# A change to a kernel

A Trainium2 kernel in Tile for eight cores. Each change is traced through the code before it is run; then its result is given, and at the end why.

## The inputs

From the reference program:

~~~python
D_MODEL = 1024
BATCH = 1
SEQ = 1024
DEPTH = 2
N_A_LAYERS = DEPTH // 2
N_B_LAYERS = DEPTH - N_A_LAYERS
MLSTM_HEADS = 8
MLSTM_QK_DIM = D_MODEL // 2 // MLSTM_HEADS
MLSTM_V_DIM = D_MODEL // MLSTM_HEADS
MLSTM_CHUNK = 64
MLSTM_SPLITS = [MLSTM_HEADS * MLSTM_QK_DIM, MLSTM_HEADS * MLSTM_QK_DIM, MLSTM_HEADS * MLSTM_V_DIM,
                MLSTM_HEADS * MLSTM_V_DIM, MLSTM_HEADS, MLSTM_HEADS]
MLSTM_IN = sum(MLSTM_SPLITS)
FOX_HEADS = 16
FOX_HEAD_DIM = D_MODEL // FOX_HEADS
FOX_BLOCK = 128
D_FF = 2816
CONV_WIDTH = 3
EPS = 1e-6
kernel_name = 'hybrid_mlstm_fox_yoco_trunk'
_drawn_inputs = setup_float32
def setup_float32(seed: int = 0) -> dict:
    key = jax.random.key(0)
    ks = jax.random.split(key, 24)
    D, H = D_MODEL, MLSTM_HEADS
    f32 = jnp.float32
    def nrm(k, shape, scale):
        return jax.random.normal(k, shape, f32) * scale
    def gain(k, shape):
        return 1.0 + 0.05 * jax.random.normal(k, shape, f32)
    x = jax.random.normal(ks[0], (BATCH, SEQ, D), f32)
    norm_mix_pre = gain(ks[1], (DEPTH, D))
    norm_mix_post = gain(ks[2], (DEPTH, D))
    norm_ffn_pre = gain(ks[3], (DEPTH, D))
    norm_ffn_post = gain(ks[4], (DEPTH, D))
    mlstm_w_in = nrm(ks[5], (N_A_LAYERS, D, MLSTM_IN), D ** -0.5)
    mlstm_b_gate = jnp.concatenate([
        nrm(ks[6], (N_A_LAYERS, H), 0.1),
        jax.random.uniform(ks[7], (N_A_LAYERS, H), f32, minval=3.0, maxval=6.0)], axis=-1)
    mlstm_norm = gain(ks[8], (N_A_LAYERS, H * MLSTM_V_DIM))
    mlstm_w_out = nrm(ks[9], (N_A_LAYERS, H * MLSTM_V_DIM, D), (H * MLSTM_V_DIM) ** -0.5)
    kv_norm = gain(ks[10], (D,))
    kv_w = nrm(ks[11], (D, 2 * D + FOX_HEADS), D ** -0.5)
    kv_b_f = jax.random.uniform(ks[12], (FOX_HEADS,), f32, minval=1.0, maxval=6.0)
    fox_w_qg = nrm(ks[13], (N_B_LAYERS, D, 2 * D), D ** -0.5)
    fox_w_out = nrm(ks[14], (N_B_LAYERS, D, D), D ** -0.5)
    ffn_w_up = nrm(ks[15], (DEPTH, D, 2 * D_FF), D ** -0.5)
    ffn_conv_w = nrm(ks[16], (DEPTH, CONV_WIDTH, 2 * D_FF), CONV_WIDTH ** -0.5)
    ffn_conv_b = nrm(ks[17], (DEPTH, 2 * D_FF), 0.02)
    ffn_w_down = nrm(ks[18], (DEPTH, D_FF, D), D_FF ** -0.5)
    return {'x': x, 'norm_mix_pre': norm_mix_pre, 'norm_mix_post': norm_mix_post,
            'norm_ffn_pre': norm_ffn_pre, 'norm_ffn_post': norm_ffn_post,
            'mlstm_w_in': mlstm_w_in, 'mlstm_b_gate': mlstm_b_gate, 'mlstm_norm': mlstm_norm,
            'mlstm_w_out': mlstm_w_out, 'kv_norm': kv_norm, 'kv_w': kv_w, 'kv_b_f': kv_b_f,
            'fox_w_qg': fox_w_qg, 'fox_w_out': fox_w_out, 'ffn_w_up': ffn_w_up,
            'ffn_conv_w': ffn_conv_w, 'ffn_conv_b': ffn_conv_b, 'ffn_w_down': ffn_w_down}
def setup_float32(seed=0):
    import zlib
    import numpy as np
    out = dict(_drawn_inputs(seed))
    spreads = {}
    factors = {}
    for name, (base, spread) in spreads.items():
        noise = np.random.default_rng([zlib.crc32(name.encode()), seed]).standard_normal(out[name].shape)
        drawn = base * np.exp(spread * noise) if base else spread * noise
        out[name] = __import__('jax').numpy.asarray(drawn.astype(out[name].dtype))
    for name, factor in factors.items():
        out[name] = (out[name] * factor).astype(out[name].dtype)
    return out
def setup_inputs():
    return {k: jnp.asarray(v).astype(jnp.bfloat16) for k, v in setup_float32(0).items()}
~~~

## The kernel

This version passes the check below. Parts that the changes do not touch are left out, as marked.

~~~python
from contextlib import ExitStack
from concourse import bass, mybir
F32 = mybir.dt.float32
BF = mybir.dt.bfloat16
ACT = mybir.ActivationFunctionType
ALU = mybir.AluOpType
AX = mybir.AxisListType
G8 = [list(range(8))]
# ... lines 9 to 15 stand in the diff
    return {"x": (None, c8, None), "mlstm_norm": (None, c8)}
def kernel(tc, ins, outs):
    nc = tc.nc
    pid = nc.partition_id()
    V, A, P, T, Y = nc.vector, nc.scalar, nc.gpsimd, nc.tensor, nc.sync
    sync_dep = mybir.DependencyInfo(mybir.DependencyClass.Sync, mybir.DependencyReason.DATA)
    with ExitStack() as es:
        cst = es.enter_context(tc.sbuf_pool(name="cst", bufs=1))
        wts = es.enter_context(tc.sbuf_pool(name="wts", bufs=1))
        reg = es.enter_context(tc.sbuf_pool(name="reg", bufs=1))
        rg2 = es.enter_context(tc.sbuf_pool(name="rg2", bufs=1))
        act = es.enter_context(tc.sbuf_pool(name="act", bufs=1))
        tmp = es.enter_context(tc.sbuf_pool(name="tmp", bufs=2))
        sml = es.enter_context(tc.sbuf_pool(name="sml", bufs=2))
        es.enter_context(tc.manual_schedule())
        mmp = es.enter_context(tc.psum_pool(name="mmp", bufs=3))
        tpp = es.enter_context(tc.psum_pool(name="tpp", bufs=2))
        def mm_tile(name):
            return mmp.tile([128, 1024], F32, name=name, tag="mm")
        def tp_tile(shape, dt, name):
            return tpp.tile(shape, dt, name=name, tag="tp")
        def rtile(shape, dt, name, off):
            return reg.tile(shape, dt, name=name, tag=name, offset=off)
        def r2tile(shape, dt, name, off):
            return rg2.tile(shape, dt, name=name, tag=name, offset=off)
        def after(inst, *deps):
            for d in deps:
                if d is not None:
                    tc.add_manual_dep(inst.ins, d.ins.name, sync_dep, reason="dma_gate")
            return inst
        A.preload_act_table_set("natural_log_exp_and_others")
        x_sb = cst.tile([128, D], BF, name="x_sb")
        Y.dma_start(out=x_sb[:], in_=ins["x"][0])
        nrow = cst.tile([40, 128], BF, name="nrow")
        A.dma_start(out=nrow[0:16, :], in_=ins["norm_mix_pre"].rearrange("l (k p) -> (l k) p", p=128))
        win = wts.tile([128, 8, 386], BF, name="win", tag="wqk")
        w_in = ins["mlstm_w_in"][0].rearrange("(k p) c -> p k c", p=128)
        Y.dma_start(out=win[:, :, 256:384], in_=w_in[:, :, bass.ds(pid * 128 + 1024, 128)])
        Y.dma_start(out=win[:, :, 384:385], in_=w_in[:, :, bass.ds(pid + 3072, 1)])
        Y.dma_start(out=win[:, :, 385:386], in_=w_in[:, :, bass.ds(pid + 3080, 1)])
        Y.dma_start(out=win[:, :, 0:64], in_=w_in[:, :, bass.ds(pid * 64, 64)])
        Y.dma_start(out=win[:, :, 64:128], in_=w_in[:, :, bass.ds(pid * 64 + 512, 64)])
        Y.dma_start(out=nrow[16:32, :], in_=ins["norm_ffn_pre"].rearrange("l (k p) -> (l k) p", p=128))
        Y.dma_start(out=nrow[32:40, :], in_=ins["kv_norm"].rearrange("(k p) -> k p", p=128))
        bgb = cst.tile([128, 16], BF, name="bgb")
        Y.dma_start(out=bgb[:], in_=ins["mlstm_b_gate"][0:1, :].partition_broadcast(128))
        mnw = cst.tile([128, 128], BF, name="mnw")
        Y.dma_start(out=mnw[:], in_=ins["mlstm_norm"][0:1, :].partition_broadcast(128))
        ones = cst.tile([128, 128], F32, name="ones")
        V.memset(ones[:], 1.0)
        idf = cst.tile([128, 128], F32, name="idf")
        P.affine_select(idf[:], ones[:], pattern=[[-1, 128]], compare_op=ALU.is_equal, fill=0.0, base=0, channel_multiplier=1)
        idb = cst.tile([128, 128], BF, name="idb")
        V.tensor_copy(idb[:], idf[:])
        mhalf = cst.tile([128, 8], F32, name="mhalf")
        V.memset(mhalf[:], -0.5)
        def rstd(src, name):
            r = sml.tile([128, src.shape[-1]], F32, name=name)
            P.tensor_tensor(r[:], src, mhalf[:, 0 : src.shape[-1]], ALU.pow)
            return r
# ... lines 76 to 82 left out
        def junk():
            return tmp.tile([128, 1024], BF, name="jk", tag="jk", bufs=1)
        def warm(n):
            w = tp_tile([128, 512], F32, "warm")
            for _ in range(n):
                T.matmul(w[:], idb[:], x_sb[:, 0:512], start=True, stop=True)
        def stats(proj, wb, name, xres=None):
# ... lines 90 to 92 left out
            yw = act.tile([128, D], BF, name=name + "yw", tag="yw")
            for q, (c, n) in enumerate(SEGS):
                sl = slice(c, c + n)
# ... lines 96 to 105 left out
                j = tmp.tile([128, 512], BF, name="jv", tag="jv", bufs=1)
# ... lines 107 to 111 left out
        def turned(xb, dB, yw=None, dA=None):
            hps = [tp_tile([128, 4, 128], F32, "hps") for _ in range(2)]
            for kt in range(8):
                sl = slice(kt * 128, kt * 128 + 128)
                o = hps[kt // 4][:, kt % 4, :]
                T.matmul(o, xb[:, sl], dB[:], start=True, stop=yw is None)
                if yw is not None:
                    T.matmul(o, yw[:, sl], dA[:], start=False, stop=True)
            return hps
        def post(proj, xres, xb, s0, wb, name):
            yw, sm = stats(proj, wb, name, xres)
            warm(12)
            r = rstd(sm[:, 0:1], "r1")
            u = sml.tile([128, 1], F32, name="u")
            V.scalar_tensor_tensor(u[:], sm[:, 1:2], r[:], sm[:, 2:3], ALU.mult, ALU.add)
            s1 = sml.tile([128, 1], F32, name="s1")
            V.scalar_tensor_tensor(s1[:], u[:], r[:], s0, ALU.mult, ALU.add)
            t1 = sml.tile([128, 1], F32, name="t1")
            V.tensor_scalar(t1[:], s1[:], 0.0, EPS, ALU.max, ALU.add)
            r2 = rstd(t1[:], "r2")
            dB = diag(r2[:], "dB")
            dA = diag(r[:], "dA", r2[:])
            return r, yw, s1, turned(xb, dB, yw, dA)
        def update(r, yw, xres, name):
            x1 = xres if name != "a" else act.tile([128, D], F32, name=name + "x", tag="xr")
            x1b = act.tile([128, D], BF, name=name + "xb", tag="xb")
            V.scalar_tensor_tensor(x1[:], yw[:], r[:], xres[:], ALU.mult, ALU.add)
            A.copy(x1b[:], x1[:])
            return x1, x1b
        def gather(hps, wcol):
            halls = [rtile([128, 8, 256], BF, f"hall{p}", p * 4096) for p in range(4)]
            srcs = [r2tile([128, 256], BF, f"hs{p}", 512 * p) for p in range(4)]
            if wcol is None:
                for p in range(2):
                    A.copy(srcs[p][:], hps[0][:, 2 * p : 2 * p + 2, :])
                    V.tensor_copy(srcs[2 + p][:], hps[1][:, 2 * p : 2 * p + 2, :])
            else:
                for p in range(2):
                    for q in range(2):
                        kt = 2 * p + q
                        A.activation(
                            srcs[p][:, q * 128 : q * 128 + 128], hps[0][:, kt, :], ACT.Copy, scale=ncol[:, wcol + kt : wcol + kt + 1]
                        )
                    V.tensor_tensor(
                        srcs[2 + p][:].rearrange("p (k t) -> p k t", k=2),
                        hps[1][:, 2 * p : 2 * p + 2, :],
                        ncol[:, wcol + 4 + 2 * p : wcol + 6 + 2 * p].unsqueeze(2).broadcast_to([128, 2, 128]),
                        ALU.mult,
                    )
            with tc.collective(replica_groups=G8, shared_outs=[h[:] for h in halls], sems=4) as cc:
                incs = []
                for p in range(4):
                    incs.append(
                        cc.remote_dma_broadcast_einops(halls[p][:], srcs[p][:], remote_sem=cc.sems[p], repeat="R p f -> S p R f")
                    )
                for p in range(4):
                    cc.wait_inc(cc.sems[p], incs[p], acquire=[halls[p][:]])
            return halls
        def hrhs(halls, kt, hf):
            o = (kt % 2) * 128
            return halls[kt // 2][:, 4 * hf : 4 * hf + 4, o : o + 128]
        def hlhs(halls, kt, r):
            o = (kt % 2) * 128
            return halls[kt // 2][:, r, o : o + 128]
        def a2a(dst, src):
# ... lines 177 to 188 stand in the diff
            az = sml.tile([128, n], F32, name=name + "az")
            V.scalar_tensor_tensor(az[:], z, -1.0, z, ALU.mult, ALU.min)
            e = sml.tile([128, n], F32, name=name + "e")
            A.activation(e[:], az[:], ACT.Exp)
            A.activation(e[:], e[:], ACT.Ln, bias=ones[:, 0:1])
            lf = sml.tile([128, n], F32, name=name + "lf")
            V.scalar_tensor_tensor(lf[:], z, 0.0, e[:], ALU.min, ALU.subtract)
            return lf
        def cumsum(lf, nh, name):
            n = nh * 8
            cs = tp_tile([128, 2 * n], F32, name + "cs")
            T.matmul(cs[:, 0:n], utri[:], lf, start=True, stop=True)
            T.matmul(cs[:, n : 2 * n], ones[:], lf, start=True, stop=True)
            inc = sml.tile([128, nh, 9], F32, name=name + "inc")
            V.memset(inc[:, :, 0:1], 0.0)
            for h in range(nh):
                V.tensor_tensor_scan(inc[:, h, 1:9], ones[:, 0:8], cs[:, n + 8 * h : n + 8 * h + 8], 0.0, ALU.mult, ALU.add)
            F = sml.tile([128, nh, 8], F32, name=name + "F")
            V.tensor_tensor(F[:], cs[:, 0:n].rearrange("p (h b) -> p h b", b=8), inc[:, :, 0:8], ALU.add)
# ... lines 208 to 220 left out
        j = junk()
        ss = sml.tile([128, 2], F32, name="ss")
        A.activation(j[:, 0:512], x_sb[:, 0:512], ACT.Square, scale=1.0 / 32, accum_out=ss[:, 0:1])
        jv = tmp.tile([128, 512], BF, name="jv", tag="jv", bufs=1)
        V.tensor_tensor_reduce(jv[:], x_sb[:, 512:1024], x_sb[:, 512:1024], 1.0 / D, 0.0, ALU.mult, ALU.add, ss[:, 1:2])
        t0e = sml.tile([128, 1], F32, name="t1")
        V.tensor_scalar(t0e[:], ss[:, 0:1], ss[:, 1:2], EPS, ALU.add, ALU.add)
        r0 = rstd(t0e[:], "r2")
        s0 = cst.tile([128, 1], F32, name="s0")
        V.tensor_add(s0[:], ss[:, 0:1], ss[:, 1:2])
        tpn = tp_tile([128, 40], BF, "tpn")
        T.transpose(tpn[:, 0:16], nrow[0:16, :], idb[:16, :16])
        ncol = cst.tile([128, 40], F32, name="ncol")
        V.tensor_copy(ncol[:, 0:16], tpn[:, 0:16])
        warm(6)
        dB = diag(r0[:], "dB")
        hps = turned(x_sb, dB)
        H = gather(hps, 0)
        warm(8)
        utri = cst.tile([128, 128], F32, name="utri")
        P.affine_select(utri[:], ones[:], pattern=[[1, 128]], compare_op=ALU.is_ge, fill=0.0, base=0, channel_multiplier=-1)
        mkp = cst.tile([128, 128], F32, name="mkp")
        V.tensor_scalar(mkp[:], utri[:], NEG, -NEG, ALU.mult, ALU.add)
        mktb = cst.tile([128, 128], BF, name="mktb")
        V.tensor_scalar(mktb[:], mkp[:], -1.0, None, ALU.mult)
        mkrb = cst.tile([128, 128], BF, name="mkrb")
        zer = rtile([128, 128], F32, "zer", 36864)
        V.memset(zer[:], 0.0)
        P.affine_select(mkrb[:], zer[:], pattern=[[-1, 128]], compare_op=ALU.is_ge, fill=NEG, base=0, channel_multiplier=1)
        sel24 = cst.tile([24, 8, 128], BF, name="sel24")
        P.affine_select(sel24[:], ones[:24, :].unsqueeze(1).broadcast_to([24, 8, 128]), pattern=[[-1, 8], [0, 128]], compare_op=ALU.is_equal, fill=0.0, base=0, channel_multiplier=1)
        sel24b = rtile([24, 8, 128], BF, "sel24b", 32768)
        for m in (8, 16):
            P.affine_select(sel24b[:], ones[:24, :].unsqueeze(1).broadcast_to([24, 8, 128]), pattern=[[-1, 8], [0, 128]], compare_op=ALU.is_equal, fill=0.0, base=-m, channel_multiplier=1)
            P.tensor_tensor(sel24[:], sel24[:], sel24b[:], ALU.add)
        vps = [mm_tile("vps0"), mm_tile("vps1")]
        qk = mm_tile("qkps")
        first_mm = None
        for kt in range(8):
# ... lines 260 to 266 stand in the diff
        wo = [wts.tile([128, 8, D], BF, name="wo0", tag="wo")]
        def load_wo(t, src, *dep):
            sv = src.rearrange("(r p) d -> p r d", p=128)
            for q in range(4):
                after(Y.dma_start(out=t[:, 2 * q : 2 * q + 2, :], in_=sv[:, 2 * q : 2 * q + 2, :]), *dep)
        def load_up(l, c, *dep):
            w = wts.tile([128, 8, 512], BF, name=f"wup{l}_{c}", tag=f"wup{c}")
            src = ins["ffn_w_up"][l].rearrange("(k p) c -> p k c", p=128)
            for gv in range(2):
                c0 = gv * 2816 + c * 256
                after(Y.dma_start(out=w[:, :, gv * 256 : gv * 256 + 256], in_=src[:, :, c0 : c0 + 256]), *dep)
            return w
        def load_down(l, c, *dep):
            w = rtile([128, 2, D], BF, f"wdn{l}_{c}", c * 4096)
            src = ins["ffn_w_down"][l].rearrange("(f p) d -> p f d", p=128)
            after(Y.dma_start(out=w[:], in_=src[:, 2 * c : 2 * c + 2, :]), *dep)
            return w
        wpost = []
        def load_wpost(nm, l, *dep):
# ... lines 286 to 337 stand in the diff
        for b in range(8):
            T.matmul(abc[:, b * 128 : b * 128 + 128], sel24[:, b, :], aT[:], start=True, stop=True)
        Mb = rtile([128, D], F32, "Mb", 16384)
        for hf in range(2):
            sl = slice(hf * 512, hf * 512 + 512)
# ... lines 343 to 373 stand in the diff
        enm = act.tile([128, 8], F32, name="enm")
        def st_unit(hf, pi):
            ps = mm_tile("stp")
            dx = rtile([128, D], BF, f"dx{pi % 2}", 28672 + 2048 * (pi % 2))
            pt = rtile([128, D], BF, f"pt{hf}{pi}", 32768 + 2048 * (2 * hf + pi))
            o = 0
            for i in PAIRS[hf][pi]:
                t0, w = piece(i, hf)
                T.matmul(ps[:, o : o + w], kT[:, 128 * i : 128 * i + 128], qT[:, t0 : t0 + w], start=True, stop=True)
                A.activation(dx[:, o : o + w], Mb[:, t0 : t0 + w], ACT.Exp, bias=ac[:, i : i + 1], scale=-1.0)
                if 128 * i >= 512 * hf:
                    dd = dx[:, o : o + 128]
                    P.affine_select(dd, dd, pattern=[[1, 128]], compare_op=ALU.is_ge, fill=0.0, base=0, channel_multiplier=-1)
                where[hf][i] = (pt, o, t0)
                o += w
            V.tensor_tensor(pt[:, 0:o], ps[:, 0:o], dx[:, 0:o], ALU.mult)
        def exp_neg_m():
            mcp = tp_tile([128, 8], F32, "mcp")
            for b in range(8):
                T.matmul(mcp[:, b : b + 1], Mb[:, b * 128 : b * 128 + 128], idf[:, 0:1], start=True, stop=True)
            mt = sml.tile([128, 8], F32, name="mt")
            V.tensor_tensor(mt[:], Ff[:, 0, :], mcp[:], ALU.add)
            A.activation(enm[:], mt[:], ACT.Exp, scale=-1.0)
        def num(hf):
            nps = mm_tile("nps")
            for jj in range(4):
                jb = 4 * hf + jj
                for i in range(jb + 1):
                    pt, o, t0 = where[hf][i]
# ... lines 403 to 440 stand in the diff
        hal = act.tile([128, 9, 16], BF, name="hal")
        V.memset(hal[:, 0:1, :], 0.0)
        def ffn(hps, l, wcol, name, mid, upd):
            hb = act.tile([128, 8, 2], BF, name=name + "hb", tag="hb")
            for g in range(2):
                V.tensor_tensor(
                    hb[:, 4 * g : 4 * g + 4, :],
                    hps[g][:, :, 126:128],
                    ncol[:, wcol + 4 * g : wcol + 4 * g + 4].unsqueeze(2).broadcast_to([128, 4, 2]),
                    ALU.mult,
                )
            with tc.collective(replica_groups=G8, shared_outs=[hal[:, 1:9, :]], sems=1) as cc:
                n = cc.remote_dma_broadcast_einops(
# ... lines 454 to 457 left out
            V.tensor_tensor(
                hT[:, 4:8, 2:130], hps[1][:], ncol[:, wcol + 4 : wcol + 8].unsqueeze(2).broadcast_to([128, 4, 128]), ALU.mult
            )
            for kt in range(4):
                A.activation(hT[:, kt, 2:130], hps[0][:, kt, :], ACT.Copy, scale=ncol[:, wcol + kt : wcol + kt + 1])
            res = upd()
            halo = V.tensor_copy(hT[:, :, 0:2], hal[:, bass.ds(pid, 1), :].rearrange("p o (k t) -> p (o k) t", t=2))
            mid(halo)
            gall = r2tile([128, 22, 128], BF, name + "g", 0)
            def gate(c, ys):
                gl = tmp.tile([128, 2, 128], F32, name="gl", tag="gl")
                A.activation(gl[:], ys[0][:], ACT.Gelu_apprx_tanh)
                (V if c == NCH - 1 else P).tensor_tensor(gall[:, 2 * c : 2 * c + 2, :], gl[:], ys[1][:], ALU.mult)
            prev = None
            for c in range(NCH):
                u = mm_tile("up")
                w = wup[l][c]
                for gv in range(2):
                    for q in range(2):
                        o = gv * 512 + q * 256
                        for kt in range(8):
                            T.matmul(
                                u[:, o : o + 130], w[:, kt, gv * 256 + q * 128 : gv * 256 + q * 128 + 128], hT[:, kt, :], start=kt == 0, stop=kt == 7
                            )
                ys = [tmp.tile([128, 2, 128], F32, name=f"cy{gv}", tag=f"cy{gv}") for gv in range(2)]
                for gv in range(2):
                    y = ys[gv]
                    us = tmp.tile([128, 2, 130], F32, name=f"us{gv}", tag=f"us{gv}")
                    A.copy(us[:], u[:, gv * 512 : gv * 512 + 512].rearrange("p (q c) -> p q c", c=256)[:, :, 0:130])
                    for q in range(2):
                        ft = gv * 22 + 2 * c + q
                        w0, w1, w2, wb = (cw[l][:, j, ft : ft + 1] for j in range(4))
                        if gv == 0:
                            A.activation(y[:, q, :], us[:, q, 2:130], ACT.Identity, bias=wb, scale=w2)
                        else:
                            (V if c == NCH - 1 else P).tensor_scalar(y[:, q, :], us[:, q, 2:130], w2, wb, ALU.mult, ALU.add)
                    for q in range(2):
                        ft = gv * 22 + 2 * c + q
                        w0, w1, w2, wb = (cw[l][:, j, ft : ft + 1] for j in range(4))
                        V.scalar_tensor_tensor(y[:, q, :], us[:, q, 1:129], w1, y[:, q, :], ALU.mult, ALU.add)
                    for q in range(2):
                        ft = gv * 22 + 2 * c + q
                        w0, w1, w2, wb = (cw[l][:, j, ft : ft + 1] for j in range(4))
                        V.scalar_tensor_tensor(y[:, q, :], us[:, q, 0:128], w0, y[:, q, :], ALU.mult, ALU.add)
# ... lines 502 to 505 left out
            A.preload_act_table_set("natural_log_exp_and_others")
            def seg(q):
                c, n = SEGS[q]
                y2 = mm_tile("ydn")
                for f in range(22):
                    T.matmul(y2[:, 0:n], gall[:, f, :], wdn[l][f // 2][:, f % 2, c : c + n], start=f == 0, stop=f == 21)
                return y2[:, 0:n]
            return seg, res
        wdn = []
        def mid0(halo):
            wup[0] += [load_up(0, c, halo) for c in range(7, NCH)]
            wdn.append([load_down(0, c, halo) for c in range(NCH)])
            wo.append(wts.tile([128, 8, D], BF, name="wo1", tag="wo"))
            load_wpost("norm_mix_post", 1)
            load_wo(wo[1], ins["fox_w_out"][0], halo)
        def mid1(halo):
# ... lines 522 to 531 stand in the diff
        first_mm = None
        for kt in range(8):
# ... lines 534 to 540 stand in the diff
        va2 = r2tile([128, 8, 2, 66], BF, "va2", 4096)
        V.memset(va2[:, :, :, 64:65], 2.0)
        bfxf = cst.tile([128, 2], F32, name="bfxf")
        V.tensor_copy(bfxf[:], bfx[:])
        c6 = act.tile([128, 8, 2, 32], BF, name="c6")
        V.memset(c6[:], 0.0)
        c6v = c6[:].rearrange("p b h c -> p h b c")
# ... lines 548 to 560 stand in the diff
            P.memset(kTh[h][64:96, :], 0.0)
            P.memset(kTh[h][64:65, :], 1.0)
# ... lines 563 to 603 stand in the diff
                jb = 4 * hf + jj
                ps = mm_tile("s1")
                w = 128 * jb + 128
                for c0 in range(0, w, 512):
                    cn = min(512, w - c0)
                    last = c0 + cn == w
                    T.matmul(
                        ps[:, c0 : c0 + cn], qTh[h][hf][:, 128 * jj : 128 * jj + 128], kTh[h][:, c0 : c0 + cn], start=True, stop=not last
                    )
                    if last:
                        T.matmul(ps[:, w - 128 : w], idb[:], mkrb[:], start=False, stop=True)
                V.tensor_reduce(mx[:, jj : jj + 1], ps[:, 0:w], AX.X, ALU.max)
            def rows():
                nmb = sml.tile([128, 4], BF, name="nmb")
                V.tensor_scalar(nmb[:], mx[:], -1.0, None, ALU.mult)
                mr = tp_tile([128, 512], F32, "mr")
                for jj in range(4):
                    T.matmul(mr[64:65, jj * 128 : jj * 128 + 128], nmb[:, jj : jj + 1], idb[:], start=True, stop=True)
                A.copy(qTh[h][hf][64:65, :], mr[64:65, :])
            return [lambda jj=jj: block(jj) for jj in range(4)], rows
        og = [tmp.tile([128, 4, 128], BF, name=f"og{hf}", tag="ho") for hf in range(2)]
        ogT = r2tile([128, 8, 128], BF, "ogT", 0)
        where2 = {}
        def pass2(h, hf):
            def pair(pi):
                ps = mm_tile("s2")
                pt = rtile([128, D], BF, f"pf{h}{pi}", 24576 + 2048 * (4 * h + pi))
                o = 0
                for i in PAIRS[hf][pi]:
                    t0, w = piece(i, hf)
                    dg = 128 * i >= 512 * hf
                    T.matmul(ps[:, o : o + w], kTh[h][:, 128 * i : 128 * i + 128], qTh[h][hf][:, t0 - 512 * hf : t0 - 512 * hf + w], start=True, stop=not dg)
                    if dg:
                        T.matmul(ps[:, o : o + 128], idb[:], mktb[:], start=False, stop=True)
                    where2[h, hf, i] = (pt, o, t0)
                    o += w
                A.activation(pt[:, 0:o], ps[:, 0:o], ACT.Exp)
            return [lambda pi=pi: pair(pi) for pi in range(len(PAIRS[hf]))]
        def pv(h, hf):
            op = tp_tile([128, 4, 66], F32, "op")
            for jj in range(4):
                jb = 4 * hf + jj
                for i in range(jb + 1):
                    pt, o, t0 = where2[h, hf, i]
                    c = o + 128 * jb - t0
                    T.matmul(op[:, jj, 0:65], pt[:, c : c + 128], va2[:, i, h, 0:65], start=i == 0, stop=i == jb)
            rs = sml.tile([128, 4], F32, name="rs")
            V.reciprocal(rs[:], op[:, :, 64])
            for jj in range(4):
                V.scalar_tensor_tensor(
                    og[hf][:, jj, h * 64 : h * 64 + 64], op[:, jj, 0:64], rs[:, jj : jj + 1], sg[:, 4 * hf + jj, h * 64 : h * 64 + 64], ALU.mult, ALU.mult
                )
        def turn(hf):
            tpt = tp_tile([128, 512], BF, "ogt")
            for jj in range(4):
                T.transpose(tpt[:, jj * 128 : jj * 128 + 128], og[hf][:, jj, :], idb[:])
# ... lines 660 to 666 stand in the diff
        for step in order:
            step()
        A.preload_act_table_set("gelu_apprx_tanh_and_others")
        ogA = r2tile([128, 8, 128], BF, "ogA", 2048)
        a2a(ogA[:], ogT[:])
        warm(8)
        r, yw, s3, hps = post(out_proj(ogA, wo[1]), x2, x2b, s2[:], wpost[2], "c")
        y3, (x3, _) = ffn(hps, 1, 24, "f1", mid1, lambda: update(r, yw, x2, "c"))
        yw, sm = stats(y3, wpost[3], "l")
        r = rstd(sm[:, 0:1], "r1")
        outv = outs[0][0].rearrange("(r p) f -> p r f", p=128)
        fins = [rtile([128, 8, 512], BF, f"fin{p}", 8192 * p) for p in range(2)]
        xo = act.tile([128, D], BF, name="xo", tag="xb")
        for p in range(2):
            sl = slice(p * 512, p * 512 + 512)
            V.scalar_tensor_tensor(xo[:, sl], yw[:, sl], r[:], x3[:, sl], ALU.mult, ALU.add)
# ... lines 683 to 691 left out
        for p in range(2):
            Y.dma_start(out=outv[:, :, p * 512 : p * 512 + 512], in_=fins[p][:])
~~~

## The check

Each version is built for the chip and then run in the instruction-level simulator with its race detector on. The run must end, and the outputs must be finite and agree with the reference within bounds. A version can fail by a data race, a semaphore race, a deadlock, NaN or inf, wrong values, a read of memory that it has not written, or a refusal by the build. The simulator fills memory that was never written with NaN and refuses most reads of bytes that still belong to an earlier tile. Tile gives a tile its slot at its first write; tiles of one tag take their slots in the order in which the code first writes them, while other ready work may be reordered; a deadlock over slots is found when the kernel is built.

## Change 1, to the kernel above

~~~diff
--- before.py
+++ after.py
@@ -9,7 +9,7 @@
 EPS = 1e-6
 D = 1024
 NEG = -1.0e30
-SEGS = ((0, 512), (512, 256), (768, 256))
+SEGS = ((0, 512), (512, 384), (896, 128))
 NCH = 11
 def input_shard_spec():
     c8 = ("core_a", "core_b", "hbm")
@@ -177,12 +177,14 @@
             with tc.collective(replica_groups=G8, shared_outs=[dst], sems=1) as cc:
                 n = cc.remote_dma_broadcast_einops(dst, src, remote_sem=cc.sems[0], rearrange="R p S f -> S p R f")
                 cc.wait_inc(cc.sems[0], n, acquire=[dst])
-        def out_proj(mixA, wo):
+        def out_proj(mixA, wo, then=None):
             def seg(q):
                 c, n = SEGS[q]
                 y = mm_tile("yo")
                 for r in range(8):
-                    T.matmul(y[:, 0:n], mixA[:, r, :], wo[:, r, c : c + n], start=r == 0, stop=r == 7)
+                    m = T.matmul(y[:, 0:n], mixA[:, r, :], wo[:, r, c : c + n], start=r == 0, stop=r == 7)
+                if q == 0 and then:
+                    then(m)
                 return y[:, 0:n]
             return seg
         def log_sigmoid(z, n, name):
@@ -260,7 +262,7 @@
             for r in range(8):
                 c0 = (r % 4) * 256
                 m = T.matmul(vps[r // 4][:, c0 : c0 + 130], hlhs(H, kt, r), win[:, kt, 256:386], start=kt == 0 and c0 % 512 == 0, stop=kt == 7 and c0 % 512 > 0)
-                first_mm = m if kt == 6 and r == 0 else first_mm
+                first_mm = first_mm or m
             for hf in range(2):
                 T.matmul(qk[:, hf * 512 : hf * 512 + 512], win[:, kt, 0:128], hrhs(H, kt, hf), start=kt == 0, stop=kt == 7)
         after(Y.dma_start(out=win[:, :, 128:256], in_=w_in[:, :, bass.ds(pid * 128 + 2048, 128)]), first_mm)
@@ -286,52 +288,62 @@
             t = cst.tile([128, D], BF, name=f"{nm}{l}", tag="wpost", bufs=2)
             after(Y.dma_start(out=t[:], in_=ins[nm][l : l + 1, :].partition_broadcast(128)), *dep)
             wpost.append(t)
-        wup = [[load_up(0, c) for c in range(4)]]
-        cwr = rtile([44, 2, 4, 128], BF, "cwr", 43008)
+        load_wpost("norm_mix_post", 0)
+        load_wo(wo[0], ins["mlstm_w_out"][0])
+        wup = [[load_up(0, 0)]]
+        cwr = act.tile([44, 2, 4, 128], BF, name="cwr", tag="yw")
         for l in range(2):
             Y.dma_start(out=cwr[:, l, 0:3, :], in_=ins["ffn_conv_w"][l].rearrange("j (t p) -> t j p", p=128))
             Y.dma_start(out=cwr[:, l, 3, :], in_=ins["ffn_conv_b"][l].rearrange("(t p) -> t p", p=128))
         bfx = cst.tile([128, 2], BF, name="bfx")
         Y.dma_start(out=bfx[:], in_=ins["kv_b_f"].rearrange("(o c) -> o c", o=1)[:, bass.ds(pid * 2, 2)].partition_broadcast(128))
-        load_wpost("norm_mix_post", 0)
         load_wpost("norm_ffn_post", 0)
-        load_wo(wo[0], ins["mlstm_w_out"][0])
-        wup[0] += [load_up(0, c) for c in range(4, 7)]
+        wup[0] += [load_up(0, 1)]
+        wkq = wts.tile([128, 8, 514], BF, name="wkq", tag="wqk")
+        kvw = ins["kv_w"].rearrange("(k p) c -> p k c", p=128)
+        qgw = ins["fox_w_qg"][0].rearrange("(k p) c -> p k c", p=128)
+        Y.dma_start(out=wkq[:, :, 0:128], in_=kvw[:, :, bass.ds(pid * 128, 128)])
+        Y.dma_start(out=wkq[:, :, 128:256], in_=kvw[:, :, bass.ds(pid * 128 + 1024, 128)])
+        Y.dma_start(out=wkq[:, :, 256:258], in_=kvw[:, :, bass.ds(pid * 2 + 2048, 2)])
+        Y.dma_start(out=wkq[:, :, 258:386], in_=qgw[:, :, bass.ds(pid * 128 + 1024, 128)])
+        Y.dma_start(out=wkq[:, :, 386:514], in_=qgw[:, :, bass.ds(pid * 128, 128)])
+        wup[0] += [load_up(0, c) for c in range(2, 5)]
         mnh = cst.tile([128, 128], F32, name="mnh")
         sgw = r2tile([128, 8, 128], BF, "sgw", 6208)
-        ops = None
-        def o_proj(rs):
+        def o_proj(ops, rs):
             for r in rs:
                 for kt in range(8):
-                    T.matmul(ops[:, r * 128 : r * 128 + 128], hlhs(H, kt, r), win[:, kt, 128:256], start=kt == 0, stop=kt == 7)
+                    T.matmul(ops[:, r % 4 * 128 : r % 4 * 128 + 128], hlhs(H, kt, r), win[:, kt, 128:256], start=kt == 0, stop=kt == 7)
         vaug = r2tile([128, 8, 130], BF, "vaug", 4096)
         V.memset(vaug[:, :, 128:129], 1.0)
         bgf = cst.tile([128, 2], F32, name="bgf")
         V.tensor_copy(bgf[:, 0:1], bgb[:, bass.ds(pid, 1)])
         V.tensor_copy(bgf[:, 1:2], bgb[:, bass.ds(pid + 8, 1)])
-        gz = act.tile([128, 2, 8], F32, name="gz")
+        gz = act.tile([128, 8, 2], F32, name="gz")
         for rg in range(2):
             pv = vps[rg][:].rearrange("p (r c) -> p r c", c=256)
-            for g in (1, 0):
-                V.tensor_scalar(gz[:, g, 4 * rg : 4 * rg + 4], pv[:, :, 128 + g], bgf[:, g : g + 1], None, ALU.add)
+            V.tensor_tensor(
+                gz[:, 4 * rg : 4 * rg + 4, :], pv[:, :, 128:130], bgf[:].unsqueeze(1).broadcast_to([128, 4, 2]), ALU.add
+            )
+        opa = tp_tile([128, 512], F32, "opa")
+        o_proj(opa, (0, 1))
+        lf = log_sigmoid(gz[:, :, 1], 8, "lm")
         for rg in range(2):
             pv = vps[rg][:].rearrange("p (r c) -> p r c", c=256)
             A.copy(vaug[:, rg * 4 : rg * 4 + 4, 0:128], pv[:, :, 0:128])
-        lf = log_sigmoid(gz[:, 1, :], 8, "lm")
         qT = rtile([64, D], BF, "qT", 24576)
         kT = rtile([64, D], BF, "kT", 26624)
-        A.activation(qT[:], qk[0:64, :], ACT.Copy, scale=0.125)
-        A.copy(kT[:], qk[64:128, :])
-        ops = mm_tile("ops")
-        o_proj(range(4))
+        V.tensor_scalar(qT[:, 0:512], qk[0:64, 0:512], 0.125, None, ALU.mult)
         Ff = cumsum(lf[:], 1, "lm")
-        o_proj(range(4, 8))
+        o_proj(opa, (2, 3))
         ac = act.tile([128, 8], F32, name="ac")
-        V.tensor_sub(ac[:], gz[:, 0, :], Ff[:, 0, :])
+        V.tensor_sub(ac[:], gz[:, :, 0], Ff[:, 0, :])
         a3 = sml.tile([128, 24], BF, name="a3")
         split3(ac[:], lambda k: a3[:, 8 * k : 8 * k + 8], "sa")
         atp = tp_tile([24, 128], BF, "atp")
         T.transpose(atp[:], a3[:], idb[:])
+        opb = mm_tile("opb")
+        o_proj(opb, (4, 5, 6, 7))
         aT = sml.tile([24, 128], BF, name="aT")
         V.tensor_copy(aT[:], atp[:])
         abc = mm_tile("abc")
@@ -343,31 +355,12 @@
             V.tensor_tensor_scan(
                 Mb[:, sl], ones[:, 0:1].broadcast_to([128, 512]), abc[:, sl], 0.0 if hf == 0 else Mb[:, 511:512], ALU.mult, ALU.max
             )
-        V.tensor_scalar(mnh[:], mnw[:], 0.5, None, ALU.mult)
+        A.copy(kT[:, 0:512], qk[64:128, 0:512])
+        A.activation(qT[:, 512:1024], qk[0:64, 512:1024], ACT.Copy, scale=0.125)
+        A.copy(kT[:, 512:1024], qk[64:128, 512:1024])
         th = junk()
-        A.activation(th[:], ops[:], ACT.Tanh, scale=0.5)
-        V.scalar_tensor_tensor(
-            sgw[:], th[:].rearrange("p (r c) -> p r c", c=128), 1.0, mnh[:].unsqueeze(1).broadcast_to([128, 8, 128]), ALU.add, ALU.mult
-        )
-        wkq = wts.tile([128, 8, 514], BF, name="wkq", tag="wqk")
-        kvw = ins["kv_w"].rearrange("(k p) c -> p k c", p=128)
-        qgw = ins["fox_w_qg"][0].rearrange("(k p) c -> p k c", p=128)
-        Y.dma_start(out=wkq[:, :, 0:128], in_=kvw[:, :, bass.ds(pid * 128, 128)])
-        Y.dma_start(out=wkq[:, :, 128:256], in_=kvw[:, :, bass.ds(pid * 128 + 1024, 128)])
-        Y.dma_start(out=wkq[:, :, 256:258], in_=kvw[:, :, bass.ds(pid * 2 + 2048, 2)])
-        Y.dma_start(out=wkq[:, :, 258:386], in_=qgw[:, :, bass.ds(pid * 128 + 1024, 128)])
-        Y.dma_start(out=wkq[:, :, 386:514], in_=qgw[:, :, bass.ds(pid * 128, 128)])
-        tpn = tp_tile([128, 40], BF, "tpn")
-        T.transpose(tpn[:], nrow[:], idb[:40, :40])
-        V.tensor_copy(ncol[:, 16:40], tpn[:, 16:40])
-        cw = []
-        for l in range(2):
-            c = cst.tile([128, 4, 44], F32, name=f"cw{l}")
-            cwp = tp_tile([128, 4, 44], BF, "cwp")
-            for g in range(4):
-                T.transpose(cwp[:, g, :], cwr[:, l, g, :], idb[:44, :44])
-            V.tensor_copy(c[:], cwp[:])
-            cw.append(c)
+        A.activation(th[:, 0:512], opa[:], ACT.Tanh, scale=0.5)
+        A.activation(th[:, 512:1024], opb[:, 0:512], ACT.Tanh, scale=0.5)
         hsT = r2tile([128, 8, 128], BF, "hsT", 0)
         hsA = r2tile([128, 8, 128], BF, "hsA", 2048)
         where = [{}, {}]
@@ -403,38 +396,63 @@
                     c = o + 128 * jb - t0
                     T.matmul(nps[:, jj * 256 : jj * 256 + 129], pt[:, c : c + 128], vaug[:, i, 0:129], start=i == 0, stop=i == jb)
             return nps
-        def head_out(hf, nps):
+        def head_norm(hf, nps):
             nv = nps[:].rearrange("p (j c) -> p j c", c=256)
             ss4 = sml.tile([128, 4], F32, name="ss4")
             den = sml.tile([128, 4], F32, name="den")
             A.activation(den[:], nv[:, :, 128], ACT.Abs)
-            for jj in range(4):
+            for jj in (0, 1):
                 j = junk()
                 A.activation(j[:, 0:128], nv[:, jj, 0:128], ACT.Square, accum_out=ss4[:, jj : jj + 1])
+            for jj in (2, 3):
+                j = tmp.tile([128, 512], BF, name="jv", tag="jv", bufs=1)
+                V.tensor_tensor_reduce(
+                    j[:, 0:128], nv[:, jj, 0:128], nv[:, jj, 0:128], 1.0, 0.0, ALU.mult, ALU.add, ss4[:, jj : jj + 1]
+                )
             V.tensor_tensor(den[:], den[:], enm[:, 4 * hf : 4 * hf + 4], ALU.max)
             V.scalar_tensor_tensor(den[:], den[:], EPS, den[:], ALU.mult, ALU.mult)
             V.scalar_tensor_tensor(den[:], ss4[:], 1.0 / 128, den[:], ALU.mult, ALU.add)
-            ff = rstd(den[:], "r4")
+            return rstd(den[:], "r4")
+        def head_out(hf, nps, ff):
+            nv = nps[:].rearrange("p (j c) -> p j c", c=256)
             hs = tmp.tile([128, 4, 128], BF, name="hs", tag="ho")
             tpt = tp_tile([128, 512], BF, "hst")
             for jj in range(4):
                 V.scalar_tensor_tensor(hs[:, jj, :], nv[:, jj, 0:128], ff[:, jj : jj + 1], sgw[:, 4 * hf + jj, :], ALU.mult, ALU.mult)
             for jj in range(4):
                 T.transpose(tpt[:, jj * 128 : jj * 128 + 128], hs[:, jj, :], idb[:])
-            A.copy(hsT[:, 4 * hf : 4 * hf + 4, :], tpt[:].rearrange("p (j c) -> p j c", c=128))
+            for g in range(2):
+                A.copy(hsT[:, 4 * hf + 2 * g : 4 * hf + 2 * g + 2, :], tpt[:, g * 256 : g * 256 + 256].rearrange("p (j c) -> p j c", c=128))
         st_unit(0, 0)
         st_unit(0, 1)
+        V.tensor_scalar(mnh[:], mnw[:], 0.5, None, ALU.mult)
+        V.scalar_tensor_tensor(
+            sgw[:], th[:].rearrange("p (r c) -> p r c", c=128), 1.0, mnh[:].unsqueeze(1).broadcast_to([128, 8, 128]), ALU.add, ALU.mult
+        )
         st_unit(1, 0)
         exp_neg_m()
         n0 = num(0)
         st_unit(1, 1)
         st_unit(1, 2)
         st_unit(1, 3)
+        f0 = head_norm(0, n0)
         n1 = num(1)
-        head_out(0, n0)
-        head_out(1, n1)
+        f1 = head_norm(1, n1)
+        head_out(0, n0, f0)
+        head_out(1, n1, f1)
         A.preload_act_table_set("gelu_apprx_tanh_and_others")
         a2a(hsA[:], hsT[:])
+        tpn = tp_tile([128, 40], BF, "tpn")
+        T.transpose(tpn[:], nrow[:], idb[:40, :40])
+        V.tensor_copy(ncol[:, 16:40], tpn[:, 16:40])
+        cw = []
+        for l in range(2):
+            c = cst.tile([128, 4, 44], F32, name=f"cw{l}")
+            cwp = tp_tile([128, 4, 44], BF, "cwp")
+            for g in range(4):
+                T.transpose(cwp[:, g, :], cwr[:, l, g, :], idb[:44, :44])
+            V.tensor_copy(c[:], cwp[:])
+            cw.append(c)
         for kt in range(8):
             V.tensor_scalar(wkq[:, kt, 0:258], wkq[:, kt, 0:258], ncol[:, 32 + kt : 33 + kt], None, ALU.mult)
             V.tensor_scalar(wkq[:, kt, 258:514], wkq[:, kt, 258:514], ncol[:, 8 + kt : 9 + kt], None, ALU.mult)
@@ -522,10 +540,11 @@
             load_wpost("norm_ffn_post", 1)
             wdn.append([load_down(1, c, halo) for c in range(NCH)])
         warm(8)
-        r, yw, s1, hps = post(out_proj(hsA, wo[0]), x_sb, x_sb, s0[:], wpost[0], "a")
+        r, yw, s1, hps = post(out_proj(hsA, wo[0], lambda m: wup[0].extend([load_up(0, c, m) for c in (5, 6)])), x_sb, x_sb, s0[:], wpost[0], "a")
         y1, (x1, x1b) = ffn(hps, 0, 16, "f0", mid0, lambda: update(r, yw, x_sb, "a"))
         r, yw, s2, hps = post(y1, x1, x1b, s1[:], wpost[1], "b")
         H = gather(hps, None)
+        warm(9)
         x2, x2b = update(r, yw, x1, "b")
         vps = [mm_tile("vps0"), mm_tile("vps1")]
         kps = mm_tile("kps")
@@ -534,7 +553,7 @@
             for r_ in range(8):
                 c0 = (r_ % 4) * 256
                 m = T.matmul(vps[r_ // 4][:, c0 : c0 + 130], hlhs(H, kt, r_), wkq[:, kt, 128:258], start=kt == 0 and c0 % 512 == 0, stop=kt == 7 and c0 % 512 > 0)
-                first_mm = m if kt == 6 and r_ == 0 else first_mm
+                first_mm = first_mm or m
             for hf in range(2):
                 T.matmul(kps[:, hf * 512 : hf * 512 + 512], wkq[:, kt, 0:128], hrhs(H, kt, hf), start=kt == 0, stop=kt == 7)
         wup.append([load_up(1, c, first_mm) for c in range(NCH)])
@@ -548,13 +567,12 @@
         fz = act.tile([128, 2, 8], F32, name="fz")
         for rg in range(2):
             pv = vps[rg][:].rearrange("p (r c) -> p r c", c=256)
-            for h in range(2):
-                V.tensor_scalar(fz[:, h, 4 * rg : 4 * rg + 4], pv[:, :, 128 + h], bfxf[:, h : h + 1], None, ALU.add)
-        for rg in range(2):
-            pv = vps[rg][:].rearrange("p (r c) -> p r c", c=256)
-            for h in range(2):
-                A.copy(va2[:, 4 * rg : 4 * rg + 4, h, 0:64], pv[:, :, h * 64 : h * 64 + 64])
-        lf2 = log_sigmoid(fz[:].rearrange("p h b -> p (h b)"), 16, "lx")
+            V.tensor_tensor(
+                fz[:, :, 4 * rg : 4 * rg + 4].rearrange("p h b -> p b h"),
+                pv[:, :, 128:130],
+                bfxf[:].unsqueeze(1).broadcast_to([128, 4, 2]),
+                ALU.add,
+            )
         kTh = [rtile([99, D], BF, f"kTh{h}", 16384 + 2048 * h) for h in range(2)]
         qTh = [[rtile([99, 512], BF, f"qTh{h}{hf}", 20480 + 1024 * (2 * h + hf)) for hf in range(2)] for h in range(2)]
         for h in range(2):
@@ -563,41 +581,45 @@
             for hf in range(2):
                 P.memset(qTh[h][hf][64:96, :], 0.0)
                 P.memset(qTh[h][hf][96:99, :], 1.0)
-        A.copy(kTh[0][0:64, :], kps[0:64, :])
-        qps = mm_tile("qps")
+        qps = [tp_tile([128, 512], F32, "qps0")]
         def q_proj(hf, kts):
             for kt in kts:
-                T.matmul(qps[:, hf * 512 : hf * 512 + 512], wkq[:, kt, 386:514], hrhs(H, kt, hf), start=kt == 0, stop=kt == 7)
-        q_proj(0, range(4))
+                T.matmul(qps[hf][:, 0:512], wkq[:, kt, 386:514], hrhs(H, kt, hf), start=kt == 0, stop=kt == 7)
+        q_proj(0, range(5))
+        lf2 = log_sigmoid(fz[:].rearrange("p h b -> p (h b)"), 16, "lx")
+        A.copy(kTh[0][0:64, 0:512], kps[0:64, 0:512])
         Cc = cumsum(lf2[:], 2, "lx")
-        q_proj(0, range(4, 8))
+        q_proj(0, range(5, 8))
+        qps.append(mm_tile("qps1"))
         q_proj(1, range(8))
+        for rg in range(2):
+            pv = vps[rg][:].rearrange("p (r c) -> p r c", c=256)
+            for h in range(2):
+                A.copy(va2[:, 4 * rg : 4 * rg + 4, h, 0:64], pv[:, :, h * 64 : h * 64 + 64])
+        A.activation(qTh[0][0][0:64, :], qps[0][0:64, :], ACT.Copy, scale=0.125)
         sg = r2tile([128, 8, 128], BF, "sgx", 6208)
         gps = mm_tile("gps")
         def g_proj(rs):
             for r_ in rs:
                 for kt in range(8):
                     T.matmul(gps[:, r_ * 128 : r_ * 128 + 128], hlhs(H, kt, r_), wkq[:, kt, 258:386], start=kt == 0, stop=kt == 7)
-        g_proj(range(4))
         nC = sml.tile([128, 2, 8], F32, name="nC")
         V.tensor_scalar(nC[:], Cc[:], -1.0, None, ALU.mult)
         split3(nC[:], lambda k: c6v[:, :, :, k], "sc")
         ctp = tp_tile([35, 1024], BF, "ctp")
         for b in range(8):
             T.transpose(ctp[:, b * 128 : b * 128 + 128], c6[:, b, :, :].rearrange("p h c -> p (h c)")[:, 0:35], idb[:])
-        V.tensor_copy(kTh[1][0:64, :], kps[64:128, :])
-        for hf in range(2):
-            sl = slice(hf * 512, hf * 512 + 512)
-            A.activation(qTh[0][hf][0:64, :], qps[0:64, sl], ACT.Copy, scale=0.125)
-            V.tensor_scalar(qTh[1][hf][0:64, :], qps[64:128, sl], 0.125, None, ALU.mult)
-        g_proj(range(4, 8))
+        V.tensor_copy(kTh[1][0:64, 0:512], kps[64:128, 0:512])
+        V.tensor_scalar(qTh[1][0][0:64, :], qps[0][64:128, :], 0.125, None, ALU.mult)
         for hf in range(2):
             sl = slice(hf * 512, hf * 512 + 512)
             A.copy(kTh[0][96:99, sl], ctp[0:3, sl])
             V.tensor_copy(kTh[1][96:99, sl], ctp[32:35, sl])
-        th = junk()
-        A.activation(th[:], gps[:], ACT.Tanh, scale=0.5)
-        P.tensor_scalar(sg[:].rearrange("p r c -> p (r c)"), th[:], 1.0, None, ALU.add)
+            if hf == 0:
+                A.copy(kTh[0][0:64, 512:1024], kps[0:64, 512:1024])
+                A.activation(kTh[1][0:64, 512:1024], kps[64:128, 512:1024], ACT.Copy)
+        A.activation(qTh[0][1][0:64, :], qps[1][0:64, 0:512], ACT.Copy, scale=0.125)
+        V.tensor_scalar(qTh[1][1][0:64, :], qps[1][64:128, 0:512], 0.125, None, ALU.mult)
         def pass1(h, hf):
             mx = sml.tile([128, 4], F32, name="mx")
             def block(jj):
@@ -660,7 +682,12 @@
             A.copy(ogT[:, 4 * hf : 4 * hf + 4, :], tpt[:].rearrange("p (j c) -> p j c", c=128))
         (a00, r00), (a10, r10), (a01, r01), (a11, r11) = pass1(0, 0), pass1(1, 0), pass1(0, 1), pass1(1, 1)
         b00, b10, b01, b11 = pass2(0, 0), pass2(1, 0), pass2(0, 1), pass2(1, 1)
-        order = a00 + a10[:2] + [r00] + a10[2:]
+        def g_out():
+            th = junk()
+            A.activation(th[:], gps[:], ACT.Tanh, scale=0.5)
+            P.tensor_scalar(sg[:].rearrange("p r c -> p (r c)"), th[:], 1.0, None, ALU.add)
+        gch = [lambda k=k: g_proj((2 * k, 2 * k + 1)) for k in range(4)]
+        order = [a00[0], a00[1], gch[0], a00[2], a00[3], gch[1], a10[0], a10[1], r00, gch[2], a10[2], a10[3], gch[3], g_out]
         order += [a01[0], b00[0], r10, a01[1], b00[1], a01[2], b10[0], a01[3], b10[1]]
         order += [a11[0], r01, lambda: pv(0, 0), a11[1], b01[0], a11[2], b01[1], lambda: pv(1, 0), a11[3], b01[2], b01[3]]
         order += [lambda: turn(0), r11, b11[0], b11[1], lambda: pv(0, 1), b11[2], b11[3], lambda: pv(1, 1), lambda: turn(1)]
~~~

### Trace

1. Hunks in order.
 - SEGS becomes 512/384/128.
 - `out_proj` gains `then`.
 - `first_mm` is the first matmul in both projections.
 - The load list is reordered. `cwr` moves from `reg` to `act` tag "yw", and the `wkq` loads (tag "wqk") move ahead of `o_proj`.
 - `ops` splits into `opa` (tag "tp") and `opb` (tag "mm"). `gz` becomes [128, 8, 2].
 - The qT/kT copies split in halves, and the `th`, `sgw`, `tpn` and `cwp` code moves.
 - `head_out` splits into `head_norm` and `head_out`, with two squares moved to VectorE.
 - `warm(9)` is added.
 - `fz` becomes one add per group; `qps` splits into a "tp" and an "mm" tile; `g_proj` moves into `order`.

2. SEGS. The segments cover 0–512, 512–896 and 896–1024. Each is at most 512 fp32, one bank, and `y[:, 0:n]` starts at the bank start. `jv` is 512 wide. Most of the `stats` body is left out, so any constant tied to 256 is unseen.

3. `then`. At q == 0 it extends `wup[0]`. Beforehand the list holds c = 0, then 1, then 2, 3, 4. The lambda adds 5 and 6, and `mid0` adds 7 to 10. `post` calls `stats` before `ffn`, so `wup[l][c]` has index c everywhere. The gate `m` is a matmul already issued.

4. Does moving `wkq` starve `o_proj`? `wkq` shares the one "wqk" slot with `win`, and its first DMA stands before the reads `win[:, kt, 128:256]`. The slot is freed only after those reads, so the SP queue stalls at `wkq`. The readers need `win[:, :, 128:256]`, whose DMA is earlier on that queue and gated on the first projection matmul. They also need `H` and PSUM slots. Behind the stalled DMA are the other `wkq` loads, then `load_up(0, c)` for c = 2..4, needed in `ffn`. `bgb`, `mnw`, `cwr`, `bfx` and `wo[0]` are all earlier. No cycle shows.

5. `cwr` under "yw" is 2·4·128·2 = 2048 bytes, the same as `yw`. Its transposes stand before `post(..., "a")`, where the first `yw` is written. The weight and bias DMAs fill both layers. `ncol[:, 16:40]` is written before the `wkq` scaling reads columns 32 and up.

6. PSUM in the first section. "mm" has three two-bank slots: `vps0`, `vps1`, `qk`. `opb` waits for a `vps` release, which follows the `gz` adds and the `vaug` copies. Those need neither `opb` nor `abc`, and `abc` takes the other `vps` slot. On "tp", `opa` holds one slot while `cs` uses the other, and `atp` follows when `cs` is freed by `F`. `opa` is read by the Tanh, whose printed ScalarE predecessors do not need `abc`. `opa` column blocks are r % 4 · 128, i.e. 0, 128, 256, 384; r = 4..7 give the same in `opb`. Each group runs kt 0..7 to completion before the next `start` clears the bits, so no open sum is lost.

7. `gz`. `pv[:, :, 128:130]` is [128, 4, 2] in PSUM and the `bgf` broadcast is in SBUF: one PSUM input. Column 1 is the forget gate, read as `gz[:, :, 1]`; column 0 feeds `ac`. The meaning is kept.

8. `th` and `sgw`. `th` is filled in halves before `sgw` reads it. The next "jk" tile, in `head_norm(0, n0)`, is written on ScalarE after `sgw`, which does not depend on it. `mnh` is written just before `sgw`.

9. `head_norm` for hf = 0, then 1. `nps = mm_tile("nps")` is PSUM and `nv` is a view of it. jj = 0, 1 use a ScalarE Square with one input. For jj = 2 and 3 the line is
 `V.tensor_tensor_reduce(j[:, 0:128], nv[:, jj, 0:128], nv[:, jj, 0:128], 1.0, 0.0, ALU.mult, ALU.add, ss4[:, jj : jj + 1])`.
 Is each operand legal? Both tensor inputs are the same 128 PSUM columns. The Trainium skill's page "PSUM — Partial Sum Buffer" says that a VectorE instruction may take at most one tensor input from PSUM, and that with two the second is read as zeros with no error. The exceptions it names are pointer scalars and the match pairs; neither fits. The earlier printed use of this instruction reads `x_sb`, in SBUF, twice. Being the same address does not make it one operand. No printed line copies `nv` to SBUF first, so the suspicion stands.

10. What it does if run as the page says: `ss4[:, 2:4]` is 0. Then `den` for those blocks is only EPS·den², and `rstd` gives about 1000/den in place of the normalised scale. `hs[:, 2:4, :]` is finite but far too large, for token blocks 2, 3, 6 and 7. The post norm removes a per-token scale only in part, because EPS and the mixture over heads with differing factors remain. A tool that enforces the operand rule refuses the instruction before any of this.

11. The rest of that hunk. `f0` and `f1` are both live in "r4", from `sml` with two buffers, as are `ss4` and `den`. `num(1)` has a slot: `n0` holds one, and the `stp` tiles are freed by their V multiplies. The two `hsT` copies cover blocks 4hf to 4hf + 3.

12. Second section. `vps0`, `vps1` and `kps` fill "mm". `qps1` is first written before the `va2` copies in code, so PE waits for a `vps` release. Those copies follow `log_sigmoid` and one `kTh` copy on ScalarE and need neither `qps1` nor `gps`, and `cumsum` stands ahead of `q_proj(1)` on PE. `qps0` holds one "tp" slot while `cs` then `ctp` use the other. This is live.

13. `kTh` rows 0–63 are written in both halves for both heads, and rows 96–98 from `ctp`. The four `qTh` tiles each get rows 0–63 before `order` runs. In `order`, `gch` runs k = 0..3, giving r = 0..7. `g_out` follows `gch[3]` and precedes `pv(0, 0)`, which reads `sg`. `gps` holds one "mm" slot meanwhile and two remain for `s1`. The `fz` add also has one PSUM input.

14. Weighing. Slots, gates and indices close. The one printed breach is the reduce of step 9, with two PSUM tensor inputs on VectorE, certain on every schedule. If the builder checks the operand rule, a refusal is met first; if it does not and the simulator copies the chip, wrong values follow. If neither models the rule, the squares are right and the version passes. The likeliest forecast is a refusal of that instruction, with real doubt about how strictly the rule is enforced.

Verdict before the run: the build refuses it (chance of passing: 40 in 100).

### Result

The version was refused by the build.

~~~text
AssertionError: custom_op TENSOR_TENSOR_REDUCE: in0 and in1 are both PSUM; copy one to SBUF first
~~~

## Trying a fix

Step 9 found this fault. The message's TENSOR_TENSOR_REDUCE is the VectorE square for jj = 2 and 3, whose in0 and in1 are both `nv[:, jj, 0:128]`. The repair must supply SBUF inputs; spare columns of `jv` hold the copy, so VectorE keeps these two squares.

~~~diff
--- before.py
+++ after.py
@@ -407,6 +407,7 @@
             for jj in (2, 3):
                 j = tmp.tile([128, 512], BF, name="jv", tag="jv", bufs=1)
+                V.tensor_copy(j[:, 128:256], nv[:, jj, 0:128])
                 V.tensor_tensor_reduce(
-                    j[:, 0:128], nv[:, jj, 0:128], nv[:, jj, 0:128], 1.0, 0.0, ALU.mult, ALU.add, ss4[:, jj : jj + 1]
+                    j[:, 0:128], j[:, 128:256], j[:, 128:256], 1.0, 0.0, ALU.mult, ALU.add, ss4[:, jj : jj + 1]
                 )
             V.tensor_tensor(den[:], den[:], enm[:, 4 * hf : 4 * hf + 4], ALU.max)
~~~

Each copy has one PSUM input, and the reduce then reads SBUF bf16 twice, the form already used on `x_sb`. Input columns 128:256 are disjoint from output 0:128, and `jv` gains no space. Rounding to bf16 before squaring should average out over 128 terms. The greater risk is a second fault hidden by the build's refusal, in the moved loads or in the wait of `qps1` for a `vps` slot; steps 4 and 12 found those live. Chance of passing: 77 in 100.

The patched version passed the check.

The run confirms that the build accepts the reduce once both inputs lie in SBUF, and that the outputs stay within bounds; the patched version was not run on a chip. The sentence above that the repair must supply SBUF inputs is stricter than the rule: one of the two inputs in SBUF would satisfy it, as the message says. The patch cures the fault and keeps the two squares on VectorE. It gives up fp32 inputs for these squares, which are rounded to bf16 first, and adds one copy for each. Passing also clears the moved loads and `qps1`, though no run tested those hunks alone.

## Why change 1 failed

The Trainium skill's page "PSUM — Partial Sum Buffer" gives the deciding rule: a VectorE instruction may take at most one tensor input from PSUM, and the build enforces it here. `nv` is a view of `nps`, which `mm_tile` takes from the PSUM pool `mmp`. Before the change all four squares were ScalarE `ACT.Square` calls, each with one tensor input, so the rule could not bite.

The trace in hindsight. The forecast was right. Step 9 decided it, by tracing both inputs to `nps = mm_tile("nps")`; step 14 left open how strictly the operand rule is enforced, and the result settles that.

Step 10 describes values that no run produced, since the build made no program. Step 2 rests partly on the left-out body of `stats`. The slot, gate and index checks are supported only indirectly: the patched version, which keeps every other part of the change, passed.

To carry over. When a change moves a square or product reduction from ScalarE to a two-input VectorE instruction, trace each tensor input to its pool: the same PSUM view passed twice counts as two PSUM inputs.
